# A change to a kernel

A Trainium2 kernel in raw Bass. Each change is traced through the code before it is run; then its result is given, and at the end why.

## The inputs

From the reference program:

~~~python
D_MODEL = 1024
BATCH = 1
SEQ = 256
DEPTH = 2
MIX_WIDTH = D_MODEL
N_MIXERS = 4
GROUP_WIDTH = MIX_WIDTH // N_MIXERS
N_GROUP_HEADS = 4
HEAD_DIM = GROUP_WIDTH // N_GROUP_HEADS
SHORT_CONV_WIDTH = 3
CHUNK = 128
IDX_HEADS = 4
IDX_DIM = 64
TOPK_MAX = 256
CONF_CONV_WIDTH = 31
Q_BLOCK = 128
ROPE_THETA = 10000.0
FFN_HIDDEN = -(-8 * D_MODEL // (3 * 256)) * 256
NORM_EPS = 1e-6
LN_EPS = 1e-5
NEG = -1e30
SPLIT_SIZES = (GROUP_WIDTH, GROUP_WIDTH, GROUP_WIDTH,
               GROUP_WIDTH, GROUP_WIDTH,
               GROUP_WIDTH, GROUP_WIDTH, GROUP_WIDTH,
               IDX_HEADS * IDX_DIM, IDX_DIM, IDX_HEADS,
               GROUP_WIDTH, GROUP_WIDTH)
IN_COLS = sum(SPLIT_SIZES)
DEPTH_2 = 1
GRID_W = 64
CTX_LEN = 256
D_MIX = D_MODEL
D_MLSTM = D_MIX // 2
MLSTM_HEADS = 4
MLSTM_DH = D_MLSTM // MLSTM_HEADS
QKV_BLOCK = 4
N_QKV_BLOCKS = D_MLSTM // QKV_BLOCK
CONV_K = 3
D_FOURIER = D_MIX - D_MLSTM
FOURIER_GROUPS = 4
D_IN_PROJ = 2 * D_MLSTM + D_FOURIER
def setup_inputs(seed=0):
    out = dict(first_inputs(seed))
    for name, value in second_inputs(seed + 1).items():
        if name != "x":
            out[name + "_2"] = value
    return out
def setup_inputs(seed=0):
    import zlib
    import numpy as np
    out = dict(_drawn_inputs(seed))
    spreads = {}
    factors = {'gmlp_ln_b': 3.81,
     'b_conf': 3.083,
     'g_post_ffn_2': 4.79,
     'mlstm_norm_w_2': 2.848,
     'b_router_group_2': 2.685,
     'b_router_expert_2': 5.661}
    for name, (base, spread) in spreads.items():
        noise = np.random.default_rng([zlib.crc32(name.encode()), seed]).standard_normal(out[name].shape)
        drawn = base * np.exp(spread * noise) if base else spread * noise
        out[name] = jnp.asarray(drawn.astype(out[name].dtype))
    for name, factor in factors.items():
        out[name] = (out[name] * factor).astype(out[name].dtype)
    return out
~~~

## The kernel

This version passes the check below. Parts that the changes do not touch are left out, as marked.

~~~python
from collections import deque
from contextlib import ExitStack
import numpy as np
import concourse.bass as bass
from concourse import mybir
F32, F32R, I32 = mybir.dt.float32, mybir.dt.float32r, mybir.dt.int32
ALU = mybir.AluOpType
ACT = mybir.ActivationFunctionType
AX = mybir.AxisListType
P = 128
T = 256
NT = T // P
D = 1024
KD = D // P
DEPTH = 2
G = 256
H = 4
HD = G // H
TOPK = 64
SHORT, LONG = 3, 31
FFN = 2816
FB = 256
NFB = FFN // FB
NEG = -1e30
TAKEN = -3e38
EPS, LN_EPS = 1e-6, 1e-5
CTX = 256
S2 = CTX + T
MW = 512
MH = 4
DH = MW // MH
NMOD = 6
ADA_BLOCKS, ADA_STEPS = 8, 64
NE, EPG, NG = 16, 4, 4
DE = 512
CAP = 64
FIXED = 4
SORTED = NE - FIXED
OVER = 8
NCHUNK = NE + OVER
PASSES = [(0, 1), (2, 3), (6, 7), (4,), tuple(range(12, NE)), (5,), (8, 9), (10, 11)] + [(c, c + 1) for c in range(NE, NCHUNK, 2)]
NPASS = len(PASSES)
MAIN = NPASS - OVER // 2
RING = 7
PICKS = TURNS = 4
PAIRS = 2 * T
WC = 8
HALVES = [(p, kind, h, e) for p in range(NPASS) for kind in range(3) for h in range(2) for e in range(len(PASSES[p]))]
EXTRA = 2
PLACES = EXTRA + 2 * RING
# ... lines 51 to 57 stand in the diff
    lent = iter(range(PLACES, PLACES + len(LENT)))
    late = iter(range(PLACES + len(LENT), PLACES + len(LENT) + len(LATE)))
    free = deque()
    for q in range(len(HALVES)):
        if q in LENT:
            home[q] = next(lent)
        elif q in LATE:
            home[q] = next(late)
        elif q < PLACES + len(LENT):
            home[q] = next(kept)
        else:
            before[q] = free.popleft()
            home[q] = home[before[q]]
        if q not in LENT:
            free.append(q)
        loads[q] = loads[before[q]] + 1 if q in before else 1
    return home, before, loads
HOME, BEFORE, LOADS = homes()
T_OFF, T_OVER = NE + OVER - FIXED, 2 * (NE + OVER - FIXED)
GRID_W, POS_BASE, ROPE_THETA = 64, 10000.0, 10000.0
C_GMIX, C_GFFN, C_SHORT = 0, KD, 2 * KD
C_LONG = C_SHORT + 2 * SHORT
C_BCONF = C_LONG + 2 * LONG
C_LNG, C_LNB, C_BS = C_BCONF + 2, C_BCONF + 4, C_BCONF + 6
N_PRM = C_BS + H
C2_PREMIX, C2_PREFFN, C2_CONV = 0, KD, 2 * KD
C2_CONVB = C2_CONV + 3 * MH
C2_NORM, C2_SKIP, C2_C = C2_CONVB + MH, C2_CONVB + 2 * MH, C2_CONVB + 3 * MH
C2_IG, C2_FG = C2_C + 2 * KD, C2_C + 2 * KD + 1
N_PRM2 = C2_FG + 1
ROWS = 32 + MH
K_ID, K_COS, K_SIN = 0, P, P + 2 * HD
K_CC = K_SIN + 2 * HD
K_SC = K_CC + P
K_DFT = K_SC + P
K_RANK = K_DFT + NT * 2 * T
FREQ = T // 2 + 1
K_SLOT = K_RANK + NE
K_BEFORE = K_SLOT + P
K_ONES = K_BEFORE + P
N_CONST = K_ONES + P
IN_COLS = {"vqi": 512, "kwi": 68, "dadg": 512, "qk": 512, "guv": 512, "abac": 512, "ah": 256}
IN_AT = dict(zip(IN_COLS, np.cumsum([0] + [KD * w for w in IN_COLS.values()])[:-1].tolist()))
BLOCK = 3 * KD * FB
GU = 2 * KD * FB
SUBS, SUB = 6, BLOCK // 6
TAPS_FIRST = 18
IN_SUBS = 20
DADG, VQI, QK, OUT0, OUT1 = 0, 4, 8, 12, 16
DVE_STEPS, POOL_STEPS = 129, 8
N_SCRATCH = 13440
class Banks:
    def __init__(self):
        self.count, self.at = [0] * 8, {}
    def add(self, bank, *names, times=1):
        for name in names:
            self.at[name] = (bank, self.count[bank])
            self.count[bank] += times
GATHERED = {1: range(0, KD)}
def next_choices(p):
    return (0, 1) if p == 0 else (p + 1,) if p + 1 not in (MAIN, NPASS) else ()
def layer_banks():
    b = Banks()
    for bank, name in [
        (0, "tx1_00"), (1, "tx1_01"), (2, "tx1_10"), (3, "tx1_11"), (4, "vqi0"), (5, "vqi1"), (6, "kwi0"),
        (7, "kwi1"), (0, "da"), (1, "dg"), (2, "riT0"), (3, "riT1"), (4, "qk0"), (5, "qk1"), (2, "sc0a"),
        (0, "sc0b"), (3, "sc1a"), (6, "sc1b"), (7, "guv0"), (6, "guv1"), (1, "ab"), (4, "ac"), (5, "ah"),
# ... lines 125 to 137 left out
def second_banks():
# ... lines 139 to 152 left out
    for n, name in enumerate(("q0", "q1", "q2", "q3", "k0", "k1", "k2", "k3")):
# ... lines 154 to 187 left out
    for p in range(NPASS):
        b.add(4, f"eG{p}")
        b.add(5, f"eU{p}")
        if p == MAIN:
# ... lines 192 to 228 left out
        self.eng, self.sem, self.base, self.n = eng, sem, base, 0
# ... lines 230 to 237 left out
def build(nc, a, out):
    ctx = ExitStack()
    with ctx:
# ... lines 241 to 244 left out
        def rounded_place(name, of, at, *shape):
            return nc.alloc_sbuf_tensor_at(name, [P, *shape], F32R, offset=placed[of] + 4 * at)
        def sem(name):
            return ctx.enter_context(nc.semaphore(name))
# ... lines 249 to 261 left out
        for n, name in enumerate(("hT", "hC", "yT")):
            placed[name] = placed["acts"] + 4 * n * KD * T
        rstd = sb("rstd", [P, 8])
        half = sb("half", [P, 8])
# ... lines 266 to 314 left out
        nmx, nms, rsum, rinv = (lay.take(NT, H) for _ in range(4))
# ... lines 316 to 358 left out
        logit, diff, above = (again.take(NT, NG + 1, EPG) for _ in range(3))
# ... lines 360 to 371 left out
        which = Region(kwi_w[:, :, :].rearrange("p k n -> p (k n)"), 544).take(NE + OVER - FIXED, NE)
# ... lines 373 to 399 left out
        hc = extra[:, 1, :].rearrange("p (k t) -> p k t", k=KD)
        hl_l = rounded_place("hl_l", "hT", 0, KD, T)
        xm_h, z_h, u_h = rest_flat[:, 8192:12288], rest_flat[:, 4096:8192], w_l[:, 0, :]
        xT = Region(scratch, N_SCRATCH, xn2_at).take(KD, T)
        squared = Region(scratch, N_SCRATCH, cb_at).take(NT, D)
        after_out = Region(scratch, N_SCRATCH, ft_at)
        w_all, partial = after_out.take(KD, 32), after_out.take(NT, P)
        fP = Region(scratch, N_SCRATCH, xn2_at).take(4, T)
        w_m = Region(scratch, N_SCRATCH, 2 * BLOCK).take(2, 4, P)
        w_f = Region(kwi_w[:, :, :].rearrange("p k n -> p (k n)"), 544).take(4, P)
        early = Region(scratch, BLOCK, cb_at)
        pos, gfin = early.take(NT, D), early.take(D)
        acc = [m[:, 1, :], m[:, 2, :]]
        szT = hC[:, 0:4, :]
        u_rows = hC[:, 4:8, :].rearrange("p k t -> p (k t)").rearrange("p (t c) -> p t c", t=NT)
        w3 = Region(m[:, 3, :], 4096)
        bd = w3.take(3, MH, P)
        w_if, w_sum = w3.take(3 * MH, 32), w3.take(P)
        E = [Region(m[:, s, :], 4096, 2048 * n).take(2, 4, T) for s in (2, 3) for n in range(2)]
        flat = blocks_w[:, :, :].rearrange("p s n -> p (s n)")
        ring = [flat[:, s * 4096:(s + 1) * 4096] for s in range(3)] + [m[:, s, :] for s in (2, 3, 1, 0)]
        ring_half = [r[:, h * 2048:(h + 1) * 2048] for r in ring for h in range(2)]
        ring_half[-2:-2] = [extra[:, n, :] for n in range(EXTRA)]
        ring_half.append(yT[:, :, :].rearrange("p k t -> p (k t)"))
        ring_half += [Region(scratch, N_SCRATCH, 4096 + 2048 * n).take(2048) for n in range(2)]
        ring_half += [rows[:, :, :].rearrange("p k t -> p (k t)") for rows in (hC, hT)]
        ahead_of_z, behind_xm, behind_z = Region(flat, 4096), Region(flat, 2 * BLOCK, 8192), Region(flat, 8192, 4096)
        qT, kT, vT = ahead_of_z.take(MH, S2), ahead_of_z.take(MH, S2), behind_xm.take(MH, S2)
        cum, rmax, gi, rr = (behind_xm.take(S2) for _ in range(4))
        vtok = behind_z.take(4, MH, DH + 1)
        gf, gx = (behind_z.take(S2) for _ in range(2))
        filled = [sem(f"filled{n}") for n in range(8)]
        drained = [sem(f"drained{n}") for n in range(8)]
        dve_step, pool_step, passed = sem("dve_step"), sem("pool_step"), sem("passed")
        ident_in, tables_in, prm2_in = sem("ident_in"), sem("tables_in"), sem("prm2_in")
        x_in, warm_ready = [sem(f"x{t}_in") for t in range(NT)], sem("warm_ready")
        prm_in, rows_ws_in, kwi_in, ab_in = sem("prm_in"), sem("rows_ws_in"), sem("kwi_in"), sem("ab_in")
        ah_in = sem("ah_in")
        m_in = [sem(f"m{n}_in") for n in range(4)]
        acc_in, ada_in, ada_step = sem("acc_in"), [sem(f"ada{n}_in") for n in range(2)], sem("ada_step")
        gu_in, down_in = ([sem(f"{w}{n}_in") for n in range(2)] for w in ("gu", "down"))
        in_hi, in_lo, h1_rounded, h1_ready = sem("in_hi"), sem("in_lo"), sem("h1_rounded"), sem("h1_ready")
        mix_rounded, mix_ready = sem("mix_rounded"), sem("mix_ready")
        ffn_hi, ffn_lo, h_rounded, h_ready = sem("ffn_hi"), sem("ffn_lo"), sem("h_rounded"), sem("h_ready")
        block_used = [sem(f"block{n}_used") for n in range(2)]
        half_ready = sem("half_ready")
        ss_ready, rstd_ready, xn_ready = sem("ss_ready"), sem("rstd_ready"), sem("xn_ready")
        ri_ready, rq_ready, ws_ready = sem("ri_ready"), sem("rq_ready"), sem("ws_ready")
        score_ready, score_masked = sem("score_ready"), sem("score_masked")
        sel_ready, sel_masked = sem("sel_ready"), sem("sel_masked")
        conv_ready, var_ready, norm_rstd = sem("conv_ready"), sem("var_ready"), sem("norm_rstd")
        v_norm, v_ready = sem("v_norm"), sem("v_ready")
        yb_ready, lg_ready, exp_ready, silu_ready = sem("yb_ready"), sem("lg_ready"), sem("exp_ready"), sem("silu_ready")
        gains_in = sem("gains_in")
        w2_hi, w2_lo, w2_first, h2_rounded, h2_ready = (sem("w2_hi"), sem("w2_lo"), sem("w2_first"), sem("h2_rounded"),
                                                        sem("h2_ready"))
        pos_in, ctx_in, heads_in, router_in = sem("pos_in"), sem("ctx_in"), sem("heads_in"), sem("router_in")
        wf_in = sem("wf_in")
        a_step, silu_c = sem("a_step"), sem("silu_c")
        xn_half, half_squares = sem("xn_half"), sem("half_squares")
        x_ready, zeros_ready, pre_ready, act_ready = sem("x_ready"), sem("zeros_ready"), sem("pre_ready"), sem("act_ready")
        e_made = sem("e_made")
        f_abs, f_log, scan_ready, e_masked, s_ready = (sem("f_abs"), sem("f_log"), sem("scan_ready"), sem("e_masked"),
                                                       sem("s_ready"))
        fy_summed, fy_hi, rc_ready, shift_ready = sem("fy_summed"), sem("fy_hi"), sem("rc_ready"), sem("shift_ready")
        h_var, h_rstd, hn_ready, y_ready = sem("h_var"), sem("h_rstd"), sem("hn_ready"), sem("y_ready")
# ... lines 466 to 472 stand in the diff
        slot_ready, y_rounded = sem("slot_ready"), sem("y_rounded")
        sorted_ready, pad_ready, xg_ready = sem("sorted_ready"), sem("pad_ready"), sem("xg_ready")
        out_ready, out_stored = sem("out_ready"), sem("out_stored")
        block = ctx.enter_context(nc.Block())
        def layer_results(l):
            return Results(filled, drained, LAY, [l * n for n in LAY.count])
        M01, M23 = 32 * DEPTH, 16 * DEPTH
        sec = Results(filled, drained, SEC, [DEPTH * n for n in LAY.count])
        B1, B0 = NFB // 2, (NFB + 1) // 2
        def exponentials(eng, h):
            if h % 2 == 0:
                eng.wait_ge(e_made, h // 2 + 1)
            else:
                sec.arrived(eng, f"rb{h // 2}1")
        @block.sync
        def _(sp):
            for t in range(NT):
                sp.dma_start(x[:, t, :], a["x"][t * P:(t + 1) * P, :]).then_inc(x_in[t], 16)
            sp.dma_start(const[:, 0:K_CC], a["const"][:, 0:K_CC]).then_inc(ident_in, 16)
            for l in range(DEPTH):
                res = layer_results(l)
                def w_in(name):
                    return a["w_in"][l, :, IN_AT[name]:IN_AT[name] + KD * IN_COLS[name]]
                def ffn_part(b, lo, hi):
                    return a["ffn"][l, b, :, lo:hi]
                def ada_part(b):
                    if b >= 2:
                        sp.wait_ge(ada_step, ADA_STEPS * l + 8 * (b - 1))
                    half = slice(2048 * (b % 2), 2048 * (b % 2 + 1))
                    if l == 0:
                        sp.dma_start(m[:, 0, half], a["w_ada"][b // 2, :, half]).then_inc(ada_in[b % 2], 16)
                    else:
                        for j in range(2):
                            sp.dma_start(m[:, b % 2, 2048 * j:2048 * (j + 1)],
                                         a["w_ada"][4 + b // 2 * 2 + j, :, half]).then_inc(ada_in[b % 2], 16)
                sp.dma_start(prm[:, :], a["prm"][l]).then_inc(prm_in, 16)
                sp.dma_start(kwi_w[:, :, :].rearrange("p k n -> p (k n)"), w_in("kwi")).then_inc(kwi_in, 16)
                if l == 0:
                    sp.dma_start(m[:, 2, :], w_in("dadg")).then_inc(m_in[2], 16)
                if l:
                    sp.wait_ge(ada_step, ADA_STEPS * l)
                sp.dma_start(m[:, 0, :], w_in("vqi")).then_inc(m_in[0], 16)
                if l == 0:
                    sp.dma_start(m[:, 1, :], w_in("qk")).then_inc(m_in[1], 16)
                    sp.dma_start(const[:, K_CC:], a["const"][:, K_CC:]).then_inc(tables_in, 16)
                sp.dma_start(lnrow.rearrange("p r n -> p (r n)"), a["gmlp_ln"][l].partition_broadcast(P)).then_inc(rows_ws_in, 16)
                sp.dma_start(wsT.rearrange("p h n -> p (h n)"), a["w_s"][l]).then_inc(rows_ws_in, 16)
                if l == 0:
                    sp.dma_start(prm2[:, :], a["prm2"]).then_inc(prm2_in, 16)
                else:
                    layer_results(l - 1).ready(sp, "y3")
                sp.dma_start(blocks_w[:, 0, 4096:6144], w_in("ah")).then_inc(ah_in, 16)
                if l:
                    layer_results(l - 1).ready(sp, "mod")
                    sp.dma_start(m[:, 1, :], w_in("qk")).then_inc(m_in[1], 16)
                sp.dma_start(blocks_w[:, 0, 0:4096], w_in("abac")).then_inc(ab_in, 16)
                res.ready(sp, "da")
                res.ready(sp, "dg")
                sp.dma_start(m[:, 3, :], w_in("guv")).then_inc(m_in[3], 16)
                for s, job in ((0, "vqi1"), (1, "qk1")):
                    src = a["w_out"][l, :, s * 4096:(s + 1) * 4096]
                    res.ready(sp, job)
                    sp.dma_start(m[:, s, :], src).then_inc(m_in[s], 16)
                if l:
                    res.ready(sp, "kwi1")
                    sp.dma_start(w_f.rearrange("p g n -> p (g n)"), a["heads_2"][:, 2048:2560]).then_inc(wf_in, 16)
                src = ffn_part(0, 0, GU)
                res.ready(sp, "ab")
                settle(sp, passed)
                sp.dma_start(blocks_w[:, 0, 0:GU], src).then_inc(gu_in[0], 16)
                sp.dma_start(blocks_w[:, 0, GU:], ffn_part(0, GU, BLOCK)).then_inc(down_in[0], 16)
                sp.dma_start(blocks_w[:, 1, 0:GU], ffn_part(1, 0, GU)).then_inc(gu_in[1], 16)
                src = ffn_part(1, GU, BLOCK)
                res.ready(sp, "av1")
                sp.dma_start(blocks_w[:, 1, GU:], src).then_inc(down_in[1], 16)
                def next_block(b, slot, used):
                    src = ffn_part(b, 0, GU)
                    res.ready(sp, "gu1", b - 2)
                    sp.dma_start(blocks_w[:, slot, 0:GU], src).then_inc(gu_in[slot], 16)
                    src = ffn_part(b, GU, BLOCK)
                    sp.wait_ge(block_used[slot], used)
                    sp.dma_start(blocks_w[:, slot, GU:], src).then_inc(down_in[slot], 16)
                res.ready(sp, "wo3")
                sp.dma_start(acc[l], a["b_ada"][l]).then_inc(acc_in, 16)
                ada_part(0)
                ada_part(1)
                if l == 0:
                    sp.dma_start(m[:, 2, :], a["w_in"][1, :, IN_AT["dadg"]:IN_AT["dadg"] + 4096]).then_inc(m_in[2], 16)
                if l == DEPTH - 1:
                    for t in range(NT):
                        sp.dma_start(ctx_x[:, t, :], a["ctx"][t * P:(t + 1) * P, :]).then_inc(ctx_in, 16)
                for b in range(2, NFB):
                    next_block(b, b % 2, B1 * l + b // 2 + b % 2)
                    if b < ADA_BLOCKS:
                        ada_part(b)
            sp.wait_ge(ada_step, ADA_STEPS * DEPTH)
            for s in range(2):
                sp.dma_start(m[:, s, :], a["w_in_2"][s]).then_inc(m_in[s], 16)
            sp.wait_ge(block_used[1], B1 * DEPTH + 1)
            sp.dma_start(gfin, a["g_final"].partition_broadcast(P)).then_inc(pos_in, 16)
            sp.dma_start(pos.rearrange("p t d -> p (t d)"), a["pos"]).then_inc(pos_in, 16)
            sp.dma_start(gb.rearrange("p q d -> p (q d)"), a["g_post"].partition_broadcast(P)).then_inc(gains_in, 16)
            sp.wait_ge(drained[3], DEPTH * LAY.count[3] + 1)
            sp.dma_start(w_rt.rearrange("p k n -> p (k n)"), a["w_router"]).then_inc(router_in, 16)
            sp.dma_start(b_rt, a["b_router"].partition_broadcast(P)).then_inc(router_in, 16)
            sec.ready(sp, "tc3")
            sp.dma_start(m[:, 3, 0:2048], a["heads_2"][:, 0:2048]).then_inc(heads_in, 16)
            sec.ready(sp, "gate3")
            sp.dma_start(m[:, 2, :], a["w_in_2"][2]).then_inc(m_in[2], 16)
            for s, job in ((1, "z1"), (0, "u1")):
                sec.ready(sp, job)
                sp.dma_start(m[:, s, :], a["w_out_2"][:, s * 4096:(s + 1) * 4096]).then_inc(m_in[s], 16)
            def half_piece(expert, kind, h):
                at = slice(kind * 4096 + h * 2048, kind * 4096 + (h + 1) * 2048)
                return a["experts"][bass.ds(expert, 1), :, at].rearrange("a p n -> p (a n)")
            def place_free(q):
                if q in BEFORE:
                    used_p, used, used_h, _ = HALVES[BEFORE[q]]
                    if used_h == 0:
                        sp.wait_ge(first_half[used], used_p + 1)
                    else:
                        sec.ready(sp, (f"eG{used_p}", f"eU{used_p}", f"eD{used_p}1")[used])
            def load_half(q, expert):
                p, kind, h, e = HALVES[q]
                src = half_piece(expert, kind, h)
                if q == LATE[0]:
                    for k in GATHERED[1][-4:]:
# ... lines 600 to 618 stand in the diff
                for q in qs:
                    p, _, _, e = HALVES[q]
                    load_half(q, PASSES[p][e])
            sec.ready(sp, f"o{MH - 1}1")
            load_first(0, 1, 2, 3, 4, 5, 6, 7, 8, 10)
            sp.wait_ge(out_half, 1)
            load_first(11, 12, 13, 14)
            sec.ready(sp, "wo3")
            load_first(*LENT_Y, 15, 16)
            sp.wait_ge(x_ready, 6)
            load_first(*LENT_A)
            for p in range(FIXED // 2):
# ... lines 631 to 640 stand in the diff
            for t in range(NT):
                for c in range(2):
                    half = slice(c * 512, (c + 1) * 512)
                    sp.wait_ge(out_ready, 2 * t + c + 1)
                    sp.dma_start(out[t * P:(t + 1) * P, half], x[:, t, half]).then_inc(out_stored, 16)
            sp.wait_ge(out_stored, 16 * 2 * NT)
        @block.tensor
        def _(pe):
            def chain(out_, pairs, first=True, last=True):
                for n, (lhsT, rhs) in enumerate(pairs):
                    ins = pe.matmul(out_, lhsT, rhs, start=first and n == 0, stop=last and n == len(pairs) - 1,
                                    skip_group_check=not (first and last))
                return ins
            def split_chain(out_, pairs, first=True, last=True):
                n = len(pairs)
                for i, ((xh, xl), (wh, wl)) in enumerate(pairs):
                    pe.matmul(out_, xh, wh, start=first and i == 0, stop=False, skip_group_check=True)
                    pe.matmul(out_, xh, wl, start=False, stop=False, skip_group_check=True)
                    ins = pe.matmul(out_, xl, wh, start=False, stop=last and i == n - 1, skip_group_check=True)
                return ins
            def unread(dst, n):
                for _ in range(n):
                    pe.matmul(dst[:, 0:2 * P], ident, const[:, K_SLOT:K_SLOT + 2 * P], start=True, stop=True)
            def modulation_sums(l, which):
                mod = layer_results(l)
                if 0 in which:
                    pe.wait_ge(ada_step, ADA_STEPS * (l + 1))
                    mod.room(pe, "mod")
                for o in which:
                    n, k, row = (o // 16, o // 2 % KD, o % 2) if l == 0 else (o // KD, o % KD, 0)
                    at = ((4 * row + 2 * n if l == 0 else 2 + 2 * n) + k // 4) * 512 + k % 4 * P
                    col = (n * KD + k) * 2 + row
                    ins = pe.matmul(bank[5][:, col:col + P], acc[l][:, at:at + P], const[:, K_ONES:K_ONES + P],
                                    start=True, stop=True)
                if len(which) and which[-1] == (31 if l == 0 else 15):
                    mod.done(ins, "mod")
            pe.wait_ge(warm_ready, 1)
            for _ in range(10):
                pe.matmul(bank[7][:, 0:T], hT[:, 0, 0:P], hT[:, 0, :], start=True, stop=True)
            pe.wait_ge(ident_in, 16)
            for l in range(DEPTH):
                res = layer_results(l)
                def to(job):
                    return bank[LAY.at[job][0]]
                def transposes(name, waits):
                    for t in range(NT):
                        if l and name == "tx1":
                            modulation_sums(l - 1, range(12 + 4 * t, 16 + 4 * t))
                        if name == "tx2":
                            res.room(pe, "tx2_11")
                            unread(bank[7], ((3, 0), (1, 0))[l][t])
                        for b in range(2):
                            waits(t, b)
                            job = f"{name}_{t}{b}"
                            res.room(pe, job)
                            for k in range(4):
                                c = (4 * b + k) * P
                                ins = pe.transpose(to(job)[:, k * P:(k + 1) * P], xn[:, t, c:c + P], ident)
                            res.done(ins, job)
                def token_job(name, w, t):
                    job, cols = f"{name}{t}", w.shape[2]
                    flat_w = w.rearrange("p k n -> p (k n)")
                    res.room(pe, job)
                    for k in range(KD):
                        n = min(P, (KD - k) * cols)
                        ins = pe.matmul(to(job)[:, 0:n], hT[:, k, t * P:(t + 1) * P], flat_w[:, k * cols:k * cols + n],
# ... lines 707 to 737 left out
                def split_by_pieces(jobs, high, low, ready):
                    wh, wl = split_view(high, low)
                    for job, _ in jobs:
# ... lines 741 to 781 left out
                for job, t, heads in (("sc0a", 0, (0, 2)), ("sc0b", 0, (1, 3)), ("sc1a", 1, (0, 2)), ("sc1b", 1, (1, 3))):
# ... lines 783 to 786 left out
                    for n, j in enumerate(heads):
# ... lines 788 to 816 left out
                for job, t, heads in (("lg0a", 0, (0, 2)), ("lg0b", 0, (1, 3)), ("lg1a", 1, (0, 2)), ("lg1b", 1, (1, 3))):
# ... lines 818 to 821 left out
                    for n, h in enumerate(heads):
# ... lines 823 to 1077 left out
            for n, (name, rows, q) in enumerate((("v", vT, 2), ("q", qT, 0), ("k", kT, 1))):
# ... lines 1079 to 1123 left out
            def head_rows(p):
                for d in range(2):
                    sec.room(pe, f"rb{p}{d}")
                for n in range(2):
                    for d in range(2):
                        r, of = 32 * d + 2 * p + n, (slice(0, 32), slice(32, ROWS))[d]
                        ins = pe.matmul(to(f"rb{p}{d}")[:, n * T:(n + 1) * T],
                                        ident[of, r:r + 1].to_broadcast([of.stop - of.start, P]),
                                        rmax[of, CTX:S2], start=True, stop=True, skip_group_check=True)
# ... lines 1133 to 1216 left out
            def partial_logits(t):
                for b in range(2):
                    sec.arrived(pe, f"t2_{t}{b}")
                sec.room(pe, f"rp{t}")
                for k in range(KD):
                    g = k % 4
                    ins = pe.matmul(to(f"rp{t}")[32 * g:32 * (g + 1), 0:P], w_all[:, k, :], xT[:, k, t * P:(t + 1) * P],
                                    start=k < 4, stop=k >= 4, skip_group_check=True)
                sec.done(ins, f"rp{t}")
            def logits(t):
                sec.arrived(pe, f"rp{t}")
                sec.room(pe, f"rt{t}")
                sec.done(pe.matmul(to(f"rt{t}")[:, 0:NG + NE], partial[:, t, :], w_sel[:, 0:NG + NE],
                                   start=True, stop=True), f"rt{t}")
            rows_of_x(0)
            sec.room(pe, "t2_10")
            unread(bank[6], 2)
            partial_logits(0)
            rows_of_x(1)
            logits(0)
            partial_logits(1)
            logits(1)
            sec.room(pe, "first0")
            unread(bank[4], 4)
            pe.wait_ge(chosen_ready, 1)
            sec.room(pe, "rank")
            before, ones = const[:, K_BEFORE:K_BEFORE + P], const[:, K_ONES:K_ONES + P]
            chain(to("rank")[:, 0:NE], [(before, chosen[:, 0, :])])
            sec.done(chain(to("rank")[:, NE:2 * NE], [(before, chosen[:, 1, :]), (ones, chosen[:, 0, :])]), "rank")
            sec.room(pe, "count")
            sec.done(chain(to("count")[:, 0:NE], [(ones, chosen[:, t, :]) for t in range(NT)]), "count")
            def gather(name, cols, w, choices):
                sec.room(pe, name)
                for n in range(512 // w):
                    k = cols * (512 // w) + n
                    pairs = [(xn_p[:, t, k * P:(k + 1) * P], choices(t)) for t in range(NT) for xn_p in (xn_h, xn_l)]
                    for i, (lhsT, rhs) in enumerate(pairs):
                        out_ = to(name)[:, n * w:(n + 1) * w]
                        if w < 512:
                            out_ = out_.rearrange("p (r q) -> p r q", r=2)
                        ins = pe.matmul(out_, lhsT, rhs, start=i == 0, stop=i == 3)
                sec.done(ins, name)
            def transposed_choice(name, p):
                sec.room(pe, name)
                for t in range(NT):
                    ins = pe.matmul(to(name)[:, t * (P + WC):(t + 1) * (P + WC)], choice[:, p % PICKS, t, :],
                                    pick_w[:, p % PICKS, WC - WC * t:P + 2 * WC - WC * t], start=True, stop=True)
                sec.done(ins, name)
            def scatter(p, results=range(4), last=False):
                for n in results:
                    t, c = n // 2, n % 2
                    if p == 0:
                        sec.room(pe, f"ye{n}")
                    for part in range(2):
                        ins = pe.matmul(bank[n][:, :], choice_t[:, p % TURNS, t * P:(t + 1) * P],
                                        y2[:, part, c * 512:(c + 1) * 512], start=p == 0 and part == 0,
                                        stop=last and part == 1, skip_group_check=True)
                    if last:
                        sec.done(ins, f"ye{n}")
            def pieces_arrived(p, kind, h):
                for e in range(len(PASSES[p])):
                    q = HALVES.index((p, kind, h, e))
                    pe.wait_ge(half_in[HOME[q]], 16 * LOADS[q])
            def weights(p, kind, h, e):
                return ring_half[HOME[HALVES.index((p, kind, h, e))]]
            def parts(p):
                w = P // len(PASSES[p])
# ... lines 1284 to 1291 stand in the diff
                            ins = pe.matmul(to(name)[rows, :], xg[:, p % 2, k, rows],
                                            weights(p, kind, h, e)[:, (k - 4 * h) * 512:(k - 4 * h + 1) * 512],
                                            start=k == 0, stop=k == KD - 1, skip_group_check=True)
                    if h == 0:
                        ins.then_inc(first_half[kind], 1)
                sec.done(ins, name)
            def expert_down(p):
                pieces_arrived(p, 2, 0)
                for c in range(2):
                    sec.room(pe, f"eD{p}{c}")
                    for j in (0, 1):
                        for e, rows in parts(p):
                            ins = pe.matmul(to(f"eD{p}{c}")[rows, :], hidden_t[:, j, rows],
                                            weights(p, 2, 0, e)[:, j * D + c * 512:j * D + (c + 1) * 512],
                                            start=j == 0, stop=False, skip_group_check=True)
                ins.then_inc(first_half[2], 1)
                def part_of_down(j, c):
                    for e, rows in parts(p):
                        ins = pe.matmul(to(f"eD{p}{c}")[rows, :], hidden_t[:, j, rows],
                                        weights(p, 2, 1, e)[:, (j - 2) * D + c * 512:(j - 2) * D + (c + 1) * 512],
# ... lines 1312 to 1318 stand in the diff
                for c in range(2):
                    if p != MAIN - 1:
                        part_of_down(2, c)
                    sec.done(part_of_down(3, c), f"eD{p}{c}")
            def gathered(p):
                ks = GATHERED.get(p, ())
                if len(ks):
                    pe.wait_ge(sorted_ready, 1)
                for k in ks:
                    gather(f"eg{k}", k, 512, lambda t: choice_all[:, t, :])
            def expert_pass(p):
                if p >= FIXED // 2:
                    pe.wait_ge(xg_ready, sum(len(q) for q in PASSES[FIXED // 2:p + 1]))
                for kind, name in enumerate((f"eG{p}", f"eU{p}")):
                    sec.room(pe, name)
                    expert_product(p, kind, name)
                gathered(p)
                if p:
                    sec.arrived(pe, f"eD{p - 1}1")
                    scatter(p - 1, (0, 1))
                sec.arrived(pe, f"eU{p}")
                sec.room(pe, f"eh{p}")
                for j in range(4):
                    ins = pe.transpose(to(f"eh{p}")[:, j * P:(j + 1) * P], hidden[:, j * P:(j + 1) * P], ident)
                sec.done(ins, f"eh{p}")
                if p:
                    scatter(p - 1, (2, 3))
                for n in next_choices(p):
                    if n < FIXED // 2:
                        pe.wait_ge(first_weights, 1)
                    else:
                        pe.wait_ge(choice_ready, n)
                    transposed_choice(f"es{n}", n)
                sec.arrived(pe, f"eh{p}")
                expert_down(p)
            unread(bank[4], 2)
            pe.wait_ge(choice_ready, 1)
            for c in range(4):
                gather(f"first{c}", c, T, lambda t: choice[:, 0:2, t, :])
            for p in range(MAIN):
                expert_pass(p)
            pe.wait_ge(table_ready, 1)
            with pe.If(pe.value_load(table_i[0:1, T_OVER:T_OVER + 1], min_val=0, max_val=OVER) > 0):
                pe.wait_ge(choice_ready, MAIN)
                transposed_choice(f"es{MAIN}", MAIN)
                for p in range(MAIN, NPASS):
                    expert_pass(p)
                sec.arrived(pe, f"eD{NPASS - 1}1")
            sec.arrived(pe, f"eD{MAIN - 1}0")
            scatter(NPASS - 1, (0,), last=True)
            sec.arrived(pe, f"eD{MAIN - 1}1")
            scatter(NPASS - 1, (1, 2, 3), last=True)
        @block.scalar
        def _(act):
            def rounded_columns(s, high, parts=range(4)):
                act.wait_ge(m_in[s], (M01, M01, M23)[s] + 16)
                if s == 0:
                    act.wait_ge(block_used[1], B1 * DEPTH + 1)
                for j in parts:
                    at = slice(j * 1024, (j + 1) * 1024)
                    act.activation(high[:, at], m[:, s, at], ACT.Copy).then_inc(w2_hi, 1)
            act.wait_ge(half_ready, 1)
            act.activation(spare[:, 4:5], half[:, 0:1], ACT.Square)
            for l in range(DEPTH):
                res = layer_results(l)
                def to(job):
                    return bank[LAY.at[job][0]]
# ... lines 1386 to 1464 left out
                act.activation(spare[:, 0:1], half[:, 0:1], ACT.Silu)
# ... lines 1466 to 1555 left out
            def modulated(name, dst, kind, row, high=None, pieces=range(4)):
# ... lines 1557 to 1559 left out
                for n in pieces:
                    sec.ready(act, f"{name}{n}")
                    for k in range(2):
                        f = 2 * n + k
                        ins = act.activation(dst[:, f, :], to(f"{name}{n}")[:, k * T:(k + 1) * T], ACT.Identity,
                                             scale=modc[:, kind + 1, f, row:row + 1], bias=modc[:, kind, f, row:row + 1])
# ... lines 1566 to 1605 left out
            act.activation(spare[:, 3:4], half[:, 0:1], ACT.Exp)
# ... lines 1607 to 1613 left out
            act.activation(spare[:, 3:4], half[:, 0:1], ACT.Exp)
# ... lines 1615 to 1627 left out
            def head_weights(h):
                for d in range(2):
                    job, of = f"rb{h // 2}{d}", h % 2 * T
                    sec.ready(act, job)
                    for c in range(4):
                        lo = P if (d, c) == (0, 3) else 0
                        hi = P if (d, c) == (1, 2) else T
                        ins = act.activation(E[h][:, d, c, lo:hi], to(job)[:, of + lo:of + hi], ACT.Exp,
# ... lines 1636 to 1715 left out
            def next_slots(p):
                w = P // len(PASSES[p])
                for e, c in enumerate(PASSES[p]):
# ... lines 1719 to 1750 left out
            for p in range(MAIN):
                expert_pass(p)
            act.wait_ge(table_ready, 1)
            with act.If(act.value_load(table_i[0:1, T_OVER:T_OVER + 1], min_val=0, max_val=OVER) > 0):
                next_slots(MAIN)
                act.wait_ge(slot_ready, MAIN + 1)
                choices(f"es{MAIN}", MAIN)
                for p in range(MAIN, NPASS):
# ... lines 1759 to 1761 left out
        def _(dve):
            dve.memset(half[:, :], -0.5).then_inc(half_ready, 1)
# ... lines 1764 to 1782 left out
            for l in range(DEPTH):
# ... lines 1784 to 1795 left out
                def gained_piece(name, gain, dst, n):
                    t, b = n // 2, n % 2
                    job = f"{name}_{t}{b}"
# ... lines 1799 to 2147 left out
            def weigh(h):
                exponentials(dve, h)
                for n, job in enumerate((f"qk{h}a", f"qk{h}b")):
                    for d in range(2):
# ... lines 2152 to 2160 left out
                        elif n == 1:
# ... lines 2162 to 2308 left out
            def slots(p, place):
                w = P // len(PASSES[p])
                for e, c in enumerate(PASSES[p]):
# ... lines 2312 to 2315 left out
            def weights(p):
                n, c = len(PASSES[p]), PASSES[p][0]
                for t in range(NT):
                    for part, src in enumerate((f32(comb_h[:, :, :]), comb_l)):
# ... lines 2320 to 2414 left out
            def picked(dst, rows, values):
                n = rows.shape[1]
                part = masked[:, 0, 0:n, :]
                S.then(dve.tensor_tensor(part, rows, values.unsqueeze(1).to_broadcast([P, n, NE]), ALU.mult))
# ... lines 2419 to 2435 left out
            def picked_both(at, rows, values):
                n = rows.shape[1]
                for t in range(NT):
                    last = S.did(dve.tensor_tensor(masked[:, t, 0:n, :], rows, values[:, t, :].unsqueeze(1).to_broadcast([P, n, NE]),
# ... lines 2440 to 2451 left out
            for p in range(1, MAIN):
                expert_pass(p)
            with dve.If(dve.value_load(table_i[0:1, T_OVER:T_OVER + 1], min_val=0, max_val=OVER) > 0):
                slot_weights(f"es{MAIN}", MAIN)
                for p in range(MAIN, NPASS):
# ... lines 2457 to 2459 left out
        def _(pool):
# ... lines 2461 to 2464 left out
            def root(S, dst, src, n, scale, eps, ready):
# ... lines 2466 to 2472 left out
                pool.tensor_tensor(rstd[:, at], v, half[:, 0:n], ALU.pow).then_inc(ready, 1)
# ... lines 2474 to 2477 left out
            for l in range(DEPTH):
# ... lines 2479 to 2506 left out
                for t in range(NT):
# ... lines 2508 to 2512 left out
                    pool.tensor_tensor(rstd[:, t:t + 1], ms[:, t:t + 1], half[:, 0:1], ALU.pow).then_inc(rstd_ready, 1)
# ... lines 2514 to 2563 left out
            def result_root(count):
                for t in range(NT):
# ... lines 2566 to 2569 left out
                    pool.tensor_tensor(rstd[:, t:t + 1], ms[:, t:t + 1], half[:, 0:1], ALU.pow).then_inc(rstd_ready, 1)
# ... lines 2571 to 2607 left out
def layouts(i):
# ... lines 2609 to 2627 left out
    for d, name in enumerate(("b_if_fwd_2", "b_if_bwd_2")):
# ... lines 2629 to 2641 left out
    for q, name in enumerate(("w_q_2", "w_k_2", "w_v_2")):
# ... lines 2643 to 2645 left out
    for d, name in enumerate(("w_if_fwd_2", "w_if_bwd_2")):
# ... lines 2647 to 2656 left out
    a["experts"] = np.concatenate([by_partition(i["w_gate_2"][0]), by_partition(i["w_up_2"][0]), by_partition(i["w_down_2"][0])], 2)
    a["const"], a["pos"] = constants()
    return {f"in_{k}": np.ascontiguousarray(v) for k, v in a.items()}
def kernel(**inputs):
# ... lines 2661 to 2664 left out
    args = {n[3:]: nc.dram_tensor(n, v.shape, F32, kind="ExternalInput").ap() for n, v in arrays.items()}
    out = nc.dram_tensor("out", (T, D), F32, kind="ExternalOutput").ap()
    build(nc, args, out)
    return run_bass_kernel_spmd(nc, [arrays], core_ids=[0]).results[0]["out"].reshape(1, T, D)
~~~

## The check

Each version is built for the chip and then run in the instruction-level simulator with its race detector on. The run must end, and the outputs must be finite and agree with the reference within bounds. A version can fail by a data race, a semaphore race, a deadlock, NaN or inf, wrong values, a read of memory that it has not written, or a refusal by the build. The simulator fills memory that was never written with NaN and refuses most reads of bytes that still belong to an earlier tile.

## Change 1, to the kernel above

~~~diff
--- before.py
+++ after.py
@@ -51,7 +51,7 @@
 LENT_Y, LENT_A = (9,), (17, 18)
 LENT = LENT_Y + LENT_A
 LATE = (36, 37)
-TAIL = tuple(q for q, (p, kind, h, _) in enumerate(HALVES) if (p, kind, h) == (MAIN - 1, 2, 1))
+TAIL = {kind: tuple(q for q, half in enumerate(HALVES) if half[:3] == (MAIN - 1, kind, 1)) for kind in (1, 2)}
 def homes():
     home, before, loads = {}, {}, {}
     kept = iter(range(PLACES))
@@ -466,7 +466,7 @@
         wo_hi, wo_first, wo_lo, y_hi, y_lo = sem("wo_hi"), sem("wo_first"), sem("wo_lo"), sem("y_hi"), sem("y_lo")
         e_diff, e_exp, first_weights = sem("e_diff"), sem("e_exp"), sem("first_weights")
         out_half, xh_ready = sem("out_half"), sem("xh_ready")
-        tail_in = sem("tail_in")
+        tail_in = {kind: sem(f"tail{kind}_in") for kind in TAIL}
         half_in = [sem(f"half{n}_in") for n in range(PLACES + len(LENT) + len(LATE))]
         first_half = [sem(f"{w}_half_used") for w in ("gate", "up", "down")]
         chosen_ready, choice_ready, table_ready = sem("chosen_ready"), sem("choice_ready"), sem("table_ready")
@@ -600,19 +600,21 @@
                         sec.ready(sp, f"eg{k}")
                 place_free(q)
                 sp.dma_start(ring_half[HOME[q]], src).then_inc(half_in[HOME[q]], 16)
-            def load_pass(p, experts):
-                for q, (of, _, _, e) in enumerate(HALVES):
-                    if of == p and q > LENT[-1] and q not in TAIL:
-                        load_half(q, experts[e])
-            def load_tail(experts):
+            def load_tail(kind, experts):
                 for part in range(2):
                     cut = slice(part * D, (part + 1) * D)
-                    for q in TAIL:
-                        _, kind, h, e = HALVES[q]
+                    for q in TAIL[kind]:
+                        _, _, h, e = HALVES[q]
                         if part == 0:
                             place_free(q)
                         sp.dma_start(ring_half[HOME[q]][:, cut], half_piece(experts[e], kind, h)[:, cut])\
-                            .then_inc((tail_in, half_in[HOME[q]])[part], 16)
+                            .then_inc((tail_in[kind], half_in[HOME[q]])[part], 16)
+            def load_pass(p, experts):
+                for q, (of, _, _, e) in enumerate(HALVES):
+                    if of == p and q > LENT[-1] and not any(q in of_kind for of_kind in TAIL.values()):
+                        load_half(q, experts[e])
+                    elif of == p and q > LENT[-1] and e == 0:
+                        load_tail(HALVES[q][1], experts)
             def chosen_experts(p):
                 return [sp.value_load(table_i[0:1, c - FIXED:c - FIXED + 1], min_val=0, max_val=NE - 1) for c in PASSES[p]]
             def load_first(*qs):
@@ -631,10 +633,7 @@
                 load_pass(p, PASSES[p])
             sp.wait_ge(table_ready, 1)
             for p in range(FIXED // 2, MAIN):
-                experts = chosen_experts(p)
-                load_pass(p, experts)
-                if p == MAIN - 1:
-                    load_tail(experts)
+                load_pass(p, chosen_experts(p))
             with sp.If(sp.value_load(table_i[0:1, T_OVER:T_OVER + 1], min_val=0, max_val=OVER) > 0):
                 for p in range(MAIN, NPASS):
                     load_pass(p, chosen_experts(p))
@@ -1284,8 +1283,14 @@
                 return [(e, slice(e * w, (e + 1) * w)) for e in range(len(PASSES[p]))]
             def expert_product(p, kind, name):
                 for h in range(2):
-                    pieces_arrived(p, kind, h)
+                    quarters = (p, kind, h) == (MAIN - 1, 1, 1)
+                    if quarters:
+                        pe.wait_ge(tail_in[1], 16 * len(TAIL[1]))
+                    else:
+                        pieces_arrived(p, kind, h)
                     for k in range(4 * h, 4 * h + 4):
+                        if quarters and k == 6:
+                            pieces_arrived(p, kind, h)
                         if p == 0 and kind == 0 and k % 2 == 0:
                             sec.arrived(pe, f"first{k // 2}")
                         for e, rows in parts(p):
@@ -1312,7 +1317,7 @@
                                         start=False, stop=j == 3, skip_group_check=True)
                     return ins
                 if p == MAIN - 1:
-                    pe.wait_ge(tail_in, 16 * len(TAIL))
+                    pe.wait_ge(tail_in[2], 16 * len(TAIL[2]))
                     part_of_down(2, 0)
                     part_of_down(2, 1)
                 pieces_arrived(p, 2, 1)
~~~

### Trace

1. The diff, in order.
   - `TAIL` becomes a dict: kind 1 and kind 2, each mapped to the second halves of pass `MAIN - 1`.
   - `tail_in` becomes two semaphores, `tail1_in` and `tail2_in`.
   - `load_tail(kind, experts)` loads one kind's tail in two column cuts. It now stands before `load_pass`.
   - `load_pass` skips tail members and calls `load_tail` when it meets the one with `e == 0`.
   - The SP loop calls only `load_pass(p, chosen_experts(p))`.
   - `expert_product` gets a `quarters` case for (MAIN-1, 1, 1), with a second wait at `k == 6`.
   - `expert_down` waits on `tail_in[2]`.

2. Numbers. `PASSES` has 8 entries plus 4 overflow pairs, so `NPASS` = 12 and `MAIN` = 8. Halves per pass are 6 times the experts: p0 0-11, p1 12-23, p2 24-35, p3 36-41, p4 42-65, p5 66-71, p6 72-83, p7 84-95. Pass 7 is (10, 11), so gate has 84-87, up has 88, 89 (h 0) and 90, 91 (h 1), and down has 92, 93 and 94, 95. Hence `TAIL` = {1: (90, 91), 2: (94, 95)}. `half[:3]` is a plain tuple of (p, kind, h), so the comparison works.

3. Could `load_pass` skip or double a half? In pass 7, q = 84..89 take `load_half`. q = 90 is in `TAIL` and e = 0, so `load_tail(1, ...)` runs. q = 91 has e = 1 and neither branch runs. 92 and 93 take `load_half`, 94 runs `load_tail(2, ...)`, and 95 does nothing. In pass 3, say, no q is in `TAIL`, so the first branch takes them all. In passes 0 and 1, q up to `LENT[-1]` = 18 fails both branches through `q > LENT[-1]`, as required since `load_first` covers those. Overflow passes hold 96-143 and contain no tail. Each half is loaded once, in the former order.

4. Are the right bytes written? `load_tail` slices `cut` 0:1024 and 1024:2048 of both `ring_half[HOME[q]]` and `half_piece(experts[e], kind, h)`. That source spans 2048 columns at kind*4096 + h*2048, with h = 1 taken from `HALVES[q]` and kind from the argument. Target and source cuts match, and `experts` has two entries for e = 0, 1.

5. What does the tensor engine read between its waits? With h = 1, k = 4 uses columns 0:512 and k = 5 uses 512:1024, both inside part 0. k = 6 and 7 use 1024:2048, part 1. The first wait is `pe.wait_ge(tail_in[1], 16 * len(TAIL[1]))` = 32. Part 0 makes exactly two increments of 16, from q 90 and 91. Could a partial mix of the two DMAs meet it? The Trainium skill's DMA page warns that DMAs sharing a semaphore can fill an intermediate count; here 32 is the whole total ever posted, so both must have landed. At `k == 6`, before the matmuls of either expert, `pieces_arrived(7, 1, 1)` waits on `half_in` of both homes.

6. Are the `half_in` counts still right? `LOADS[q]` counts one load of 16 per half. Part 0 posts to `tail_in[1]` and part 1 posts to `half_in[HOME[q]]`, which gives one 16 per half. Overflow passes using the same homes therefore still see 16*LOADS. The two parts are consumed by two separate waits, so nothing relies on part 1 finishing after part 0.

7. Places. Counting `free` by hand: 16 kept homes serve the non-lent q below 19, and 19..35 pop 17 entries (0-8, 10-16, 19). 36 and 37 get new homes and only append, so q = 38 pops 20. From then on `BEFORE[q]` = q - 18. Thus 90 follows 72 and 91 follows 73 (p6 gate, h 0). `place_free` waits `first_half[0]` >= 7, the gate increment of pass 6. That increment sits on the last matmul of h = 0 (attached through `ins`), and the tensor engine's matmuls complete in program order, so the reads of 72 and 73 are done.
   Part 1 of each follows that same `place_free` in SP order, even though it is called only for `part == 0`.

8. Could the interleave deadlock? Part 1 of q 90 now stands behind `place_free(91)`. That needs only pass 6's gate, whose pieces are 72-75, issued long before. The tensor engine reaches k = 6 of pass 7's up only afterwards, and SP's wait needs nothing from pass 7. For 92..95, `BEFORE` is 74..77: eG6 or the first up half of pass 6, again all earlier than pass 7. No cycle is found.

9. Reuse after the tail. The next load of home(90) is q = 108 and of home(91) is q = 109, both in pass 9. Their `place_free` has used_h = 1 and kind 1, so `sec.ready(sp, "eU7")`. `sec.done(ins, name)` follows the last up matmul, and PE had by then passed both `tail_in[1]` and `half_in`. So both part DMAs and all reads precede the overwrite, and the semaphore increment of 108 is ordered after the wait for 90. If the overflow branch is not taken, nothing follows.

10. The down path. `load_tail(2, ...)` posts 32 on `tail_in[2]`, and the wait asks for 16*2 = 32. `part_of_down(2, c)` reads (j-2)*1024 + c*512, that is 0:1024, part 0. `pieces_arrived(p, 2, 1)` comes before j = 3, which reads part 1. Had a single semaphore been kept, a mixed count would have mattered; separate names keep kind 1's 32 out of it.

11. Accumulation and build rules. A wait between k = 5 and k = 6 leaves `start=k == 0` and the rows as they were, and no other matmul is added inside the group. The expert values from `chosen_experts(7)` are used by `load_half` and `load_tail` alike, as before.
    One more semaphore: the declarations printed add up to about 153, against 256 in the Trainium skill. Python scope: `load_tail` is defined before it is called, and `kind` is its parameter, so the `_, _, h, e` unpacking does not clobber it.

12. Weighing. The riskiest new access is the k = 4 and 5 matmuls of pass 7's up product, which read weights before `half_in` arrives. It is closed by `pe.wait_ge(tail_in[1], 16 * len(TAIL[1]))` with a total of exactly 32 and columns 0:1024. Neither a race, a cycle nor a wrong slice was found, so the forecast is that the version passes.

Verdict before the run: it passes the check (chance of passing: 95 in 100).

### Result

The version passed the check.

## Why change 1 passed

A near version failed with a semaphore race:

~~~text
SemaphoreRace: PE (I-5210) waits for semaphore $217 tail_in >= 32, which can be met by SP (I-811) (incremented it to 16), SP (I-817) (incremented it to 32) and also by SP (I-845) (incremented it to 48), SP (I-851) (incremented it to 64): on hardware the wait may pass after either.
~~~

From that version to this one:

~~~diff
--- before.py
+++ after.py
@@ -467,5 +467,5 @@
         e_diff, e_exp, first_weights = sem("e_diff"), sem("e_exp"), sem("first_weights")
         out_half, xh_ready = sem("out_half"), sem("xh_ready")
-        tail_in = sem("tail_in")
+        tail_in = {kind: sem(f"tail{kind}_in") for kind in TAIL}
         half_in = [sem(f"half{n}_in") for n in range(PLACES + len(LENT) + len(LATE))]
         first_half = [sem(f"{w}_half_used") for w in ("gate", "up", "down")]
@@ -609,5 +609,5 @@
                             place_free(q)
                         sp.dma_start(ring_half[HOME[q]][:, cut], half_piece(experts[e], kind, h)[:, cut])\
-                            .then_inc((tail_in, half_in[HOME[q]])[part], 16)
+                            .then_inc((tail_in[kind], half_in[HOME[q]])[part], 16)
             def load_pass(p, experts):
                 for q, (of, _, _, e) in enumerate(HALVES):
@@ -1286,5 +1286,5 @@
                     quarters = (p, kind, h) == (MAIN - 1, 1, 1)
                     if quarters:
-                        pe.wait_ge(tail_in, 16 * len(TAIL[1]))
+                        pe.wait_ge(tail_in[1], 16 * len(TAIL[1]))
                     else:
                         pieces_arrived(p, kind, h)
@@ -1318,5 +1318,5 @@
                     return ins
                 if p == MAIN - 1:
-                    pe.wait_ge(tail_in, 16 * (len(TAIL[1]) + len(TAIL[2])))
+                    pe.wait_ge(tail_in[2], 16 * len(TAIL[2]))
                     part_of_down(2, 0)
                     part_of_down(2, 1)
~~~

The easiest place to break is the early read in pass 7's up product. k = 4 and 5 run after `pe.wait_ge(tail_in[1], 16 * len(TAIL[1]))`, before `half_in` is checked.

Each `tail_in[kind]` gets exactly two increments of 16: part 0 of 90 and 91 for kind 1, of 94 and 95 for kind 2. So 32 is the whole total of `tail_in[1]`, and it is reached only when both part 0 pieces have landed. Columns 0:1024 are then present. k = 6 and 7 wait for part 1 through `pieces_arrived(p, kind, h)`.

The near version had one `tail_in`, waited on for 32 and then for 64. Its message lists SP increments to 16 and 32, then to 48 and 64, as able to meet PE's wait for `>= 32`. The last two are likely the part 0 loads of 94 and 95. SP issues those after `place_free`, whose `BEFORE` halves are 76 and 77, so it waits only for `first_half[1] >= 7` from pass 6. Nothing orders them after PE's wait, nor after the two increments that it counts.

The message gives the rule: a wait is a race when it can also be met by increments that are ordered neither after it nor after the increments it counts. The Trainium skill's DMA page gives the chip reason: DMAs in flight on one semaphore can fill each other's count before the earlier one has landed. Stale weights on a chip: not run.

The trace in hindsight. The forecast was right. Step 5 decided it, with "32 is the whole total ever posted". Step 10 named the danger of one shared semaphore, which the near run confirms. The recount agrees: `TAIL` is (90, 91) and (94, 95), `BEFORE[q]` is q - 18 from 38 on, 108 and 109 follow 90 and 91, and the printed declarations give 153 semaphores. The pass settles, for the simulator, the doubt over deadlock in step 8, and the one over reuse in step 9 only if the overflow branch was taken. The bodies of `sec.ready` and `sec.done`, which step 9 uses, are left out.

To carry over. When a change adds a second group of DMAs with its own wait, check whether the later group's increments can be issued before the first wait has passed. If they can, and nothing orders them after the first group's increments either, a wait for the first group's count alone on one shared semaphore is a race; here the cure is that each group's wait equals the full total of a semaphore of its own.
